# A change to a kernel

A Trainium2 kernel in raw Bass for eight cores. Each change is traced through the code before it is run; then its result is given, and at the end why.

## The inputs

From the reference program:

~~~python
D_MODEL = 1024
BATCH = 8
SEQ = 2048
DEPTH = 1
GRID_W = 64
NA_HEADS = 8
NA_HEAD_DIM = 64
NA_WIN_ROWS = 8
NA_WIN_COLS = 16
DIFF_HEADS = 4
DIFF_QK_DIM = 64
DIFF_V_DIM = 2 * DIFF_QK_DIM
Q_BLOCK = 128
MEM_TOKENS = 256
MEM_HEADS = 4
MEM_HEAD_DIM = 128
D_FF = 2816
N_BRANCH = 3
NORM_EPS = 1e-6
NA_WIDTH = NA_HEADS * NA_HEAD_DIM
DIFF_QK_WIDTH = DIFF_HEADS * 2 * DIFF_QK_DIM
DIFF_V_WIDTH = DIFF_HEADS * DIFF_V_DIM
MEM_WIDTH = MEM_HEADS * MEM_HEAD_DIM
IN_WIDTH = 3 * NA_WIDTH + 2 * DIFF_QK_WIDTH + DIFF_V_WIDTH + MEM_WIDTH
def setup_inputs(seed: int = 0) -> dict:
    key = jax.random.key(seed)
    ks = jax.random.split(key, 32)
    f32 = jnp.float32
    nrm = lambda k, shape, scale: jax.random.normal(k, shape, f32) * scale
    gain = lambda k, shape: 1.0 + 0.05 * jax.random.normal(k, shape, f32)
    L, D = DEPTH, D_MODEL
    return {
        "x": jax.random.normal(ks[0], (BATCH, SEQ, D), f32),
        "mem": jax.random.normal(ks[1], (BATCH, MEM_TOKENS, D), f32),
        "ffn1_norm": gain(ks[2], (L, D)),
        "ffn1_w_gate": nrm(ks[3], (L, D, D_FF), D ** -0.5),
        "ffn1_w_up": nrm(ks[4], (L, D, D_FF), D ** -0.5),
        "ffn1_w_down": nrm(ks[5], (L, D_FF, D), D_FF ** -0.5),
        "mix_norm": gain(ks[6], (L, D)),
        "w_in": nrm(ks[7], (L, D, IN_WIDTH), D ** -0.5),
        "na_rpb": nrm(ks[8], (L, NA_HEADS, 2 * NA_WIN_ROWS - 1, 2 * NA_WIN_COLS - 1), 0.1),
        "diff_lambda_q1": nrm(ks[9], (L, DIFF_QK_DIM), 0.1),
        "diff_lambda_k1": nrm(ks[10], (L, DIFF_QK_DIM), 0.1),
        "diff_lambda_q2": nrm(ks[11], (L, DIFF_QK_DIM), 0.1),
        "diff_lambda_k2": nrm(ks[12], (L, DIFF_QK_DIM), 0.1),
        "diff_subln": gain(ks[13], (L, DIFF_V_DIM)),
        "mem_norm": gain(ks[14], (L, D)),
        "w_mem_kv": nrm(ks[15], (L, D, 2 * MEM_WIDTH), D ** -0.5),
        "w_gate": nrm(ks[16], (L, D, N_BRANCH * D), D ** -0.5),
        "b_gate": nrm(ks[17], (L, N_BRANCH * D), 0.01),
        "w_br_na": nrm(ks[18], (L, NA_WIDTH, D), NA_WIDTH ** -0.5),
        "w_br_diff": nrm(ks[19], (L, DIFF_V_WIDTH, D), DIFF_V_WIDTH ** -0.5),
        "w_br_mem": nrm(ks[20], (L, MEM_WIDTH, D), MEM_WIDTH ** -0.5),
        "w_out": nrm(ks[21], (L, D, D), D ** -0.5),
        "ffn2_norm": gain(ks[22], (L, D)),
        "ffn2_w_gate": nrm(ks[23], (L, D, D_FF), D ** -0.5),
        "ffn2_w_up": nrm(ks[24], (L, D, D_FF), D ** -0.5),
        "ffn2_w_down": nrm(ks[25], (L, D_FF, D), D_FF ** -0.5),
        "final_norm": gain(ks[26], (D,)),
    }
~~~

## The kernel

This version passes the check below. Parts that the changes do not touch are left out, as marked.

~~~python
import contextlib
import numpy as np
import concourse.bass as bass
import concourse.mybir as mybir
from concourse.bass_utils import run_bass_kernel_spmd
F32 = mybir.dt.float32
BF16 = mybir.dt.bfloat16
AF = mybir.ActivationFunctionType
ALU = mybir.AluOpType
S = 2048
D = 1024
NT = 16
KD = 8
# ... lines 14 to 16 left out
LAM_INIT = 0.2
SLOPES = [2.0 ** (-8.0 * (i + 1) / 4) for i in range(4)]
# ... lines 19 to 22 left out
SEMS = (
    ["xa0", "xa1", "xa2", "xa3", "x1", "x2", "x3", "par", "mwq", "ident", "mem", "wkv0", "wkv1", "nab", "wout", "gfin",
     "wsl0", "wsl1", "wm0", "wm1", "out0", "out1", "out2", "out3", "eps", "setup"]
    + [f"n{s}_{k}" for s in (1, 2, 3, 4) for k in ("ss", "ln", "rstd", "hb", "tr", "hT", "ob")]
# ... lines 27 to 37 stand in the diff
        return [(kt, 5 + 4 * t + kt) for kt in range(4)]
    if t >= 14:
        return [(kt, 13 + 4 * (t - 14) + (kt - 12)) for kt in range(12, 16)]
    return [(kt, kt - t + 2) for kt in range(t - 2, t + 3)]
# ... lines 42 to 47 left out
def build_nab(rpb):
    out = np.empty((8, 21, 128, 128), np.float32)
    idx = np.arange(128)
    for v, (t, kt) in enumerate(na_variant_reps()):
        qr = 2 * t + idx // 64
# ... lines 53 to 76 left out
def build_nc():
    nc = bass.Bass("TRN2", target_bir_lowering=False)
    def din(name, shape):
        return nc.dram_tensor(name, list(shape), F32, kind="ExternalInput").ap()
# ... lines 81 to 86 left out
    wgate_d = din("w_gate", [D, 3072])
    wbr_d = [din("w_br_mem", [512, D]), din("w_br_na", [512, D]), din("w_br_diff", [512, D])]
    wout_d = din("w_out", [D, D])
    NPAR = 441
# ... lines 91 to 94 left out
    qaug_d = din("qaug", [2, 4, 512])
    corr_d = din("corr", [128, 4, 128])
# ... lines 97 to 99 left out
    hT = nc.alloc_sbuf_tensor("hT", [128, KD, S], BF16)
    par = nc.alloc_sbuf_tensor("par", [128, NPAR], F32)
    identb = nc.alloc_sbuf_tensor("identb", [128, 128], BF16)
    stat = nc.alloc_sbuf_tensor("stat", [128, 64], F32)
    epsb = nc.alloc_sbuf_tensor("epsb", [128, 1], F32)
    RB = 110592
    R = nc.alloc_sbuf_tensor("R", [128, RB // 4], F32)
    def rv(off, nbytes, dt, pat=None, **kw):
        assert off % 4 == 0 and nbytes % 4 == 0 and off + nbytes <= RB
        v = R[:, off // 4:(off + nbytes) // 4]
        if dt is not F32:
            v = v.bitcast(dt)
        if pat:
            v = v.rearrange(pat, **kw)
        return v
    banks = [nc.alloc_psum_tensor("B%d" % i, [128, 512], F32) for i in range(3)]
    pairs = [nc.alloc_psum_tensor("P%d" % i, [128, 1024], F32) for i in range(2)]
    last_bank = nc.alloc_psum_tensor("B7", [128, 512], F32)
    def bk(i):
        if 3 <= i <= 6:
            return pairs[(i - 3) // 2][:, 512 * ((i - 3) % 2):512 * ((i - 3) % 2) + 512]
        return last_bank[:, :] if i == 7 else banks[i][:, :]
    def bkb(i):
        return bk(i).bitcast(BF16)
    def kpn(w2d):
        return w2d.rearrange("(k p) n -> p k n", p=128)
# ... lines 126 to 129 left out
    sublnc = stat[:, 37:38]
# ... lines 131 to 145 left out
    oT = rv(32768, 16384, BF16, "p (k n) -> p k n", k=4)
    junk_m = rv(86144, 2048, BF16)
    SB = 55296
    qT = rv(SB, 4096, BF16)
    nq = [rv(49152 + i * 8192, 4096, BF16) for i in range(2)]
    nk = [rv(53248 + i * 8192, 4096, BF16) for i in range(2)]
    notok = [rv(65536 + i * 256, 256, BF16) for i in range(8)]
    nw = [rv(67712 + i * 2048, 2048, BF16, "p (k n) -> p k n", k=KD) for i in range(3)]
    nE = [[rv(73856 + i * 2560 + hh * 1280, 1280, BF16) for hh in range(2)] for i in range(2)]
    nv = [rv(80000 + i * 4224, 4160, BF16, "p (t h c) -> p t h c", t=NT, h=2) for i in range(2)]
    nb = [rv(88448 + i * 10752, 10752, BF16) for i in range(2)]
    nbt = [b.rearrange("p (h v q) -> p h v q", h=2, v=21) for b in nb]
    wsl = [[rv(SB + 12416 + s * 6144 + i * 2048, 2048, BF16, "p (k n) -> p k n", k=KD) for i in range(3)]
# ... lines 159 to 168 left out
    wkvs = [rv(off, 8192, BF16, "p (k n) -> p k n", k=KD) for off in (40960, 32768)]
    wmq = [rv(24576 + h * 2048, 2048, BF16, "p (k n) -> p k n", k=KD) for h in range(4)]
    mv = rv(65536, 2112, BF16, "p (t h c) -> p t h c", t=2, h=4)
    mq = [rv(49152 + h * 4096, 4096, BF16) for h in range(4)]
# ... lines 173 to 191 stand in the diff
    with contextlib.ExitStack() as es:
        sm = {n: es.enter_context(nc.semaphore(n)) for n in SEMS}
        block = es.enter_context(nc.Block())
# ... lines 195 to 199 left out
        def inverse_root(e, s, t0, nt, nth):
            e.activation(out=tmps[t0 // 4][:, t0 % 4:t0 % 4 + nt], in_=ss[:, t0:t0 + nt], func=AF.Ln, scale=1.0 / D,
                         bias=epsb[:, 0:1])._wait_ge(sm[f"n{s}_ss"], t0 + nt).then_inc(sm[f"n{s}_ln"], 1)
# ... lines 203 to 248 left out
        def dve_norm_tile(e, s, t, gcol):
            e.tensor_tensor(
# ... lines 251 to 253 left out
                op=ALU.mult)._wait_ge(sm[f"n{s}_tr"], t + 1).then_inc(sm[f"n{s}_hT"], 1)
# ... lines 255 to 263 left out
        def pool_ffn_pair(e, s, wg_d, wu_d, pi):
            sl = pi % 3
            if pi >= 3:
                e.wait_ge(sm[f"f{s}_up"], pair_done(pi - 3))
            e.dma_start(out=wgs[s][sl], in_=kpn(wg_d[:, pi * 256:(pi + 1) * 256])).then_inc(sm[f"f{s}_w{sl}"], 16)
            e.dma_start(out=wus[s][sl], in_=kpn(wu_d[:, pi * 256:(pi + 1) * 256])).then_inc(sm[f"f{s}_w{sl}"], 16)
        def pool_ffn_down(e, s, wd_d, gi):
# ... lines 271 to 274 left out
            elif s == 2:
                e.wait_ge(sm["wo_p"], 32)
# ... lines 277 to 284 left out
        def pe_ffn(e, s):
            for gi, grp in enumerate(GROUPS):
                ncg, c0, u0 = 2 * len(grp), 2 * grp[0], units_before(gi)
                for i, (cl, n) in enumerate(ffn_units(gi)):
                    u = u0 + i
                    pi, cc = grp[cl // 2], cl % 2
                    sl = pi % 3
                    pg, pu = bk(u % 2), bk(2 + u % 2)
                    if n == 0 and cc == 0:
                        e.wait_ge(sm[f"f{s}_w{sl}"], 32 * (pi // 3 + 1))
                    if u == 0 and s == 2:
                        e.wait_ge(sm["wo_x"], 32)
# ... lines 297 to 379 left out
        def act_mem_norm(e, i):
# ... lines 381 to 387 left out
            if i == 2:
                e.activation(out=tmps[0][:, 0:2], in_=ssm, func=AF.Ln, scale=1.0 / D,
                             bias=epsb[:, 0:1])._wait_ge(sm["m_ss"], 2).then_inc(sm["m_ln"], 1)
# ... lines 391 to 425 left out
        def pool_memkv(e):
# ... lines 427 to 433 left out
            e.dma_start(out=wkvs[1], in_=kpn(wkv_d[:, 512:1024])).then_inc(sm["wkv1"], 16)
# ... lines 435 to 462 left out
        def pe_mem(e):
            def project(i):
                h, n = i // 4, i % 4
                for k in range(KD):
                    ins = e.matmul(bk(2 if i in (1, 3) else 7), lhsT=wmq[h][:, k, :], rhs=hT[:, k, n * 512:(n + 1) * 512],
                                   start=(k == 0), stop=(k == KD - 1))
                    if k == 0 and i >= 2:
                        ins._wait_ge(sm["m_q"], i - 1 if i < 4 else i)
                ins.then_inc(sm["m_qp"], 1)
# ... lines 472 to 492 left out
            def turned(i):
                if i:
                    e.wait_ge(sm["m_oT"], i)
                for j in range(4):
                    ins = e.transpose(out=bkb(2)[:, j * 128:(j + 1) * 128], in_=mo[i % 2][:, j, :],
                                      identity=identb[:])
                    if j == 0:
                        ins._wait_ge(sm["m_on"], 2 * i + 2)
                ins.then_inc(sm["m_ot"], 1)
# ... lines 502 to 530 left out
        def dve_mem(e):
            def turned(i):
                e.tensor_copy(out=oT[:, i // 4, (i % 4) * 512:(i % 4 + 1) * 512], in_=bkb(2)[:, 0:512]
                              )._wait_ge(sm["m_ot"], i + 1).then_inc(sm["m_oT"], 1)
            for i in range(16):
# ... lines 536 to 549 left out
                if i:
                    turned(i - 1)
            turned(15)
        def pool_merge(e, b, c):
            sl = c % 2
# ... lines 555 to 569 stand in the diff
                ins.then_inc(sm["g_gp"], 1)
# ... lines 571 to 577 stand in the diff
                ins.then_inc(sm["g_yp"], 1)
            gate(0)
            for i in range(32):
                if i + 1 < 32:
                    gate(i + 1)
                if i == 0:
                    branch_ready()
                output(i)
        def act_merge(e, b):
            for i in range(32):
# ... lines 588 to 590 left out
                e.activation(out=sigs[b][i % 2], in_=bk(3 + i % 3), func=AF.Sigmoid, bias=par[:, bcol:bcol + 1]
                             )._wait_ge(sm["g_gp"], 32 * b + i + 1).then_inc(sm["g_sig"], 1)
        def dve_merge(e, b):
            for i in range(32):
                c, n = i // 4, i % 4
                mslice = mergedT[:, c, n * 512:(n + 1) * 512]
                e.wait_ge(sm["g_yp"], 32 * b + i + 1)
                e.tensor_tensor(out=tts[b][i % 2] if b else mslice, in0=bk(i % 3), in1=sigs[b][i % 2], op=ALU.mult
                                )._wait_ge(sm["g_sig"], 32 * b + i + 1).then_inc(sm["g_y"], 1)
# ... lines 600 to 623 stand in the diff
                e.wait_ge(sm["a_mul"], 32 * (hp - 1))
# ... lines 625 to 669 stand in the diff
                kt0, _, w = window(i)
# ... lines 671 to 677 stand in the diff
                        ins = e.matmul(bk(i % 2)[:, hh * 65:(hh + 1) * 65], lhsT=nE[i % 2][hh][:, c * 128:(c + 1) * 128],
                                       rhs=nv[hp % 2][:, kt0 + c, hh, :], start=(hh == 0 and c == 0), stop=(c == w - 1),
                                       skip_group_check=True)
# ... lines 681 to 708 stand in the diff
                w = window(i)[2]
                for hh in range(2):
                    if hh == 0:
# ... lines 712 to 740 stand in the diff
                if i % 16 == 0 and hh == 0:
                    e.wait_ge(sm["a_bias"], 8 * (hp + 1))
                E = nE[i % 2][hh][:, 0:128 * w]
                e.tensor_tensor(out=E, in0=E, in1=nbt[hp % 2][:, hh, v0:v0 + w, :].rearrange("p v q -> p (v q)"), op=ALU.mult
                                )._wait_ge(sm["a_exp"], 2 * i + hh + 1).then_inc(sm["a_mul"], 1)
            def normed(i):
                o2 = bk(i % 2)[:, 0:130].rearrange("p (h c) -> p h c", h=2)
                rc = stat[:, 44 + 2 * (i % 2):46 + 2 * (i % 2)]
                if i >= 2:
# ... lines 750 to 774 stand in the diff
                    JOB[kind, blk] = nj
                    nj += 1
        JOB["T", 16] = nj
        def load_df_w(e, h):
            li = 8 + h
            if h >= 2:
                e.wait_ge(sm["d_job"], JOB["q", 4 * h - 6] + 1)
            for i, c0 in enumerate((O_DQ, O_DK, O_DV)):
                e.dma_start(out=wsl[li % 2][i], in_=kpn(win_d[:, c0 + h * 128:c0 + (h + 1) * 128])
                            ).then_inc(sm[f"wsl{li % 2}"], 16)
        def load_df_aug(e, h):
            if h >= 2:
# ... lines 787 to 803 stand in the diff
        def pe_df(e):
            def q_mm(bank, blk, k):
                return e.matmul(bank, lhsT=wsl[(blk // 4) % 2][0][:, k, :],
                                rhs=hT[:, k, (blk % 4) * 512:(blk % 4 + 1) * 512], start=(k == 0), stop=(k == KD - 1))
            def k_mm(bank, h, n, k):
                return e.matmul(bank, lhsT=wsl[h % 2][1][:, k, :], rhs=hT[:, k, n * 512:(n + 1) * 512],
                                start=(k == 0), stop=(k == KD - 1))
            def v_mm(bank, h, g, tt, k):
# ... lines 812 to 836 stand in the diff
                if kt == 0:
                    e.wait_ge(sm["d_qr"], blk + 1)
                    if n == 0:
                        e.wait_ge(sm[f"d_aug{h % 2}"], 32 * (h // 2 + 1))
# ... lines 841 to 847 stand in the diff
                    ql, qr = dq[blk % 2][m]
                    if kt // 4 != n:
                        ins = e.matmul(ps, lhsT=kk, rhs=ql if kt // 4 < n else qr, start=True, stop=True)
                    else:
                        c = 128 * jj
                        if jj:
                            e.matmul(ps[:, 0:c], lhsT=kk, rhs=qr[:, 0:c], start=True, stop=True)
                        e.matmul(ps[:, c:512], lhsT=kk, rhs=ql[:, c:512], start=True, stop=False)
                        ins = e.matmul(ps[:, c:c + 128], lhsT=identb[:], rhs=corr[:, h, :], start=False, stop=True)
                ins.then_inc(sm["d_s"], 1)
            def values(U):
# ... lines 859 to 865 stand in the diff
                for a in range(8):
                    j, m = a // 2, a % 2
                    ins = e.matmul(banks[a // 3][:, (a % 3) * 129:(a % 3) * 129 + 129],
                                   lhsT=dE[U % 3][:, m * 512 + j * 128:m * 512 + j * 128 + 128],
                                   rhs=dv[h % 2][:, kt, 0:129], start=(kt == 0 and a % 3 == 0), stop=(kt == NT - 1),
# ... lines 871 to 875 left out
            def job_q(blk, ks):
                for k in ks:
                    ins = q_mm(bk(7), blk + 1, k)
                    if k == 0:
                        ins._wait_ge(sm["d_free"], JOB["q", blk])
                    if k == KD - 1:
                        ins.then_inc(sm["d_job"], 1)
            def job_k(blk, ks):
                for k in ks:
                    ins = k_mm(bk(7), blk // 4 + 1, blk % 4, k)
                    if k == 0:
                        ins._wait_ge(sm["d_free"], JOB["k", blk])
                    if k == KD - 1:
                        ins.then_inc(sm["d_job"], 1)
            def job_v(blk, halves):
                for i in halves:
                    for k in range(4 * (i % 2), 4 * (i % 2) + 4):
                        ins = v_mm(bk(7), blk // 4 + 1, blk % 4, i // 2, k)
                        if i == 0 and k == 0:
                            ins._wait_ge(sm["d_free"], JOB["v", blk])
                if 7 in halves:
                    ins.then_inc(sm["d_job"], 1)
            def job_t(blk):
                e.wait_ge(sm["d_wn"], blk)
                e.wait_ge(sm["d_free"], JOB["T", blk])
                for j in range(4):
                    ins = e.transpose(out=bkb(7)[:, j * 128:(j + 1) * 128], in_=wn[:, j * 128:(j + 1) * 128],
                                      identity=identb[:])
                ins.then_inc(sm["d_job"], 1)
            def jobs(U):
# ... lines 906 to 908 left out
                if blk < 12 and 5 <= kt <= 8:
                    if kt == 5 and blk % 4 == 0:
                        e.wait_ge(sm[f"wsl{(blk // 4 + 1) % 2}"], 48 * ((blk // 4 + 1) // 2 + 1))
                    job_v(blk, [2 * (kt - 5), 2 * (kt - 5) + 1])
                if blk < 12 and 10 <= kt <= 13:
# ... lines 914 to 920 stand in the diff
                e.wait_ge(sm["d_exp"], U + 1)
                if U + 2 < 256:
                    scores(U + 2)
                values(U)
                jobs(U)
            job_t(16)
        def act_df(e):
# ... lines 928 to 932 left out
            for U in range(256):
                blk, kt = U // 16, U % 16
                e.activation(out=dE[U % 3], in_=pairs[U % 2][:, :], func=AF.Exp,
                             bias=-SLOPES[blk // 4] * 512.0 * abs(kt // 4 - blk % 4)
                             )._wait_ge(sm["d_s"], U + 1).then_inc(sm["d_exp"], 1)
# ... lines 938 to 951 stand in the diff
                e.tensor_copy(out=dk[h % 2][0][0:64, c], in_=bank[0:64, :])._wait_ge(sm["d_job"], job + 1)
                e.tensor_copy(out=dk[h % 2][1][64:128, c], in_=bank[64:128, :]).then_inc(sm["d_free"], 1)
            def free_v(bank, h, g, job):
                e.tensor_copy(out=dv[h % 2][:, 4 * g:4 * g + 4, 0:128], in_=bank.rearrange("p (t c) -> p t c", t=4)
                              )._wait_ge(sm["d_job"], job + 1).then_inc(sm["d_free"], 1)
            def free_q(bank, blk, job):
                for m in range(2):
                    r = slice(64 * m, 64 * m + 64)
                    ins = e.tensor_scalar(out=dq[blk % 2][m][0][r, :], in0=bank[r, :], scalar1=0.125, scalar2=None,
                                          op0=ALU.mult)
                    if m == 0:
                        ins._wait_ge(sm["d_job"], job + 1)
                ins.then_inc(sm["d_free"], 1)
                for m in range(2):
                    r = slice(64 * m, 64 * m + 64)
                    ins = e.tensor_copy(out=dq[blk % 2][m][1][r, :], in_=dq[blk % 2][m][0][r, :]
                                        )._wait_ge(sm["d_free"], job + 1)
                ins.then_inc(sm["d_qr"], 1)
# ... lines 970 to 987 left out
            def normed(blk):
                e.tensor_tensor(out=wn.rearrange("p (j c) -> p j c", j=4), in0=dA[:, :, 0, 0:128],
                                in1=drs.unsqueeze(2).to_broadcast([128, 4, 128]), op=ALU.mult
                                )._wait_ge(sm["d_rs"], blk).then_inc(sm["d_wn"], 1)
            def free_t(blk):
# ... lines 993 to 1008 stand in the diff
                if blk < 15:
                    free_q(bk(7), blk + 1, JOB["q", blk])
                if blk < 12:
                    free_v(bk(7), blk // 4 + 1, blk % 4, JOB["v", blk])
# ... lines 1013 to 1029 left out
        def dve_final(e, t):
# ... lines 1031 to 1034 left out
            e.scalar_tensor_tensor(out=outb[t % 4], in0=xs[:, t, :], scalar=rstd[:, t:t + 1], in1=gfin,
                                   op0=ALU.mult, op1=ALU.mult)._wait_ge(sm["n4_rstd"], t + 1).then_inc(sm["n4_ob"], 1)
        def pe_out(e):
            e.wait_ge(sm["wout"], 16)
            for i in range(32):
                t, j = i // 2, i % 2
                if i >= 4:
                    e.wait_ge(sm["wo_x"], i - 3)
                elif i == 0:
                    e.wait_ge(sm["g_sig"], 96)
                elif i >= 2:
                    e.wait_ge(sm["g_y"], 93 + i)
                if t % 4 == 0 and j == 0:
                    e.wait_ge(sm["g_m"], 61 + t // 4)
# ... lines 1049 to 1052 left out
                ins.then_inc(sm["wo_p"], 1)
                if j and t >= 4:
                    pe_norm_tile(e, 3, t - 4)
        def dve_out(e):
            for i in range(32):
                t, j = i // 2, i % 2
                xt = xs[:, t, j * 512:(j + 1) * 512]
                e.tensor_tensor(out=xt, in0=bk(4 + i % 4) if i % 4 < 2 else bk(i % 4 - 2), in1=xt, op=ALU.add
                                )._wait_ge(sm["wo_p"], i + 1).then_inc(sm["wo_x"], 1)
                if j and t >= 4:
                    dve_norm_tile(e, 3, t - 4, 16)
        def pe(e):
            e.wait_ge(sm["ident"], 16)
            for t in range(4):
                pe_norm_tile(e, 1, t)
            pe_ffn(e, 1)
            pe_memkv(e)
# ... lines 1070 to 1076 stand in the diff
            pe_ffn(e, 2)
        def act(e):
            e.wait_ge(sm["eps"], 1)
            act_norm_first(e)
# ... lines 1081 to 1090 left out
            for t in range(NT):
                act_norm_tile(e, 3, t, lambda t: e.wait_ge(sm["wo_x"], 2 * t + 2))
            act_ffn(e, 2)
            act_final(e)
        def dve(e):
            e.memset(epsb[:], EPS).then_inc(sm["eps"], 1)
            e.wait_ge(sm["par"], 16)
            for t in range(4):
                dve_norm_tile(e, 1, t, 0)
            dve_ffn(e, 1)
            for t in range(12, 16):
                dve_norm_tile(e, 2, t, 8)
            dve_memkv(e)
# ... lines 1104 to 1110 stand in the diff
            dve_out(e)
            dve_ffn(e, 2)
            for t in range(13, 16):
                dve_final(e, t)
        def pool(e):
            e.dma_start(out=identb[:], in_=ident_d[:, :]).then_inc(sm["ident"], 16)
# ... lines 1117 to 1124 left out
                if c == 3:
                    load_na_bias(e, 1)
            for hp in range(1, 4):
# ... lines 1128 to 1144 stand in the diff
            pool_merge(e, 2, 1)
            e.wait_ge(sm["d_job"], JOB["T", 16] + 1)
            e.dma_start(out=wout, in_=kpn(wout_d[:, :])).then_inc(sm["wout"], 16)
# ... lines 1148 to 1150 left out
        def sp(e):
            e.dma_start(out=par[:], in_=par_d[:, :]).then_inc(sm["par"], 16)
# ... lines 1153 to 1160 left out
            e.wait_ge(sm["wo_p"], 32)
# ... lines 1162 to 1174 left out
def kernel(x, mem, ffn1_norm, ffn1_w_gate, ffn1_w_up, ffn1_w_down, mix_norm, w_in, na_rpb,
# ... lines 1176 to 1183 left out
    par = np.concatenate([
# ... lines 1185 to 1187 left out
    par = np.ascontiguousarray(par, dtype=np.float32)
# ... lines 1189 to 1209 left out
~~~

## The check

Each version is built for the chip and then run in the instruction-level simulator with its race detector on. The run must end, and the outputs must be finite and agree with the reference within bounds. A version can fail by a data race, a semaphore race, a deadlock, NaN or inf, wrong values, a read of memory that it has not written, or a refusal by the build. The simulator fills memory that was never written with NaN and refuses most reads of bytes that still belong to an earlier tile. The race detector takes semaphore waits and drains, with what follows from them, as order. Queue order serves between TensorE's matmuls and transposes, except in the row-tile case below; on another engine it does not order a compute instruction's write after an earlier compute instruction's read, whatever the distance. It also counts as data races, when nothing orders them, two engines on one PSUM bank and 32-partition quadrant, reads included; two matmuls from different row tiles of one tiling mode into one bank and quadrant; and two Pool instructions in which different Q7 cores both read or both write the same 16 partitions, the cores being counted from each operand's start partition. A wait on an engine's compute instruction covers its earlier compute instructions. Most reads of SBUF or PSUM bytes last written under another tensor's name are refused, padding included.

## Change 1, to the kernel above

~~~diff
--- before.py
+++ after.py
@@ -27,11 +27,11 @@
     + [f"f{s}_{k}" for s in (1, 2) for k in ("w0", "w1", "w2", "wd0", "wd1", "gate", "up", "silu", "glu", "down", "x")]
     + [f"m_{k}" for k in ("ss", "ln", "rstd", "nb", "tr", "nT", "k", "mk", "vp", "mv", "one",
                           "qp", "q", "s", "exp", "pv", "rc", "on", "ot", "oT")]
-    + [f"a_{k}" for k in ("w0", "w1", "w2", "one", "job", "free", "bias", "s", "exp", "mul", "pv", "rc", "on")]
-    + [f"d_{k}" for k in ("zero", "one", "con", "aug0", "aug1", "job", "free", "qr", "s", "exp", "acc", "raw", "rc", "w",
+    + [f"a_{k}" for k in ("w0", "w1", "w2", "one", "job", "free", "bias", "s", "exp", "mul", "pv", "rc", "on", "oT")]
+    + [f"d_{k}" for k in ("zero", "zero0", "con", "con1", "aug0", "aug1", "job", "free", "qr", "s", "exp", "acc", "raw", "rc", "w",
                           "ms", "ln", "rs", "wn", "oT")]
     + [f"g_{k}" for k in ("yp", "gp", "sig", "y", "m")]
-    + ["lam", "lamx", "wo_p", "wo_x"]
+    + ["subln", "lam", "lamx", "wo_p", "wo_x"]
 )
 def na_key_tiles(t):
     if t <= 1:
@@ -173,19 +173,22 @@
     mE = [rv(80000 + i * 2048, 2048, BF16) for i in range(2)]
     mo = [rv(85120 + i * 1024, 1024, BF16, "p (j c) -> p j c", j=4) for i in range(2)]
     mrc = [stat[:, 4 * i:4 * i + 4] for i in range(2)]
-    wbrs = [rv(49152 + i * 1024, 1024, BF16, "p (k n) -> p k n", k=4) for i in range(2)]
-    wgts = [rv(51200 + i * 2048, 2048, BF16, "p (k n) -> p k n", k=KD) for i in range(2)]
+    wmo = [49152, 92544, 49152]
+    wbrs = [[rv(o + i * 1024, 1024, BF16, "p (k n) -> p k n", k=4) for i in range(2)] for o in wmo]
+    wgts = [[rv(o + 2048 + i * 2048, 2048, BF16, "p (k n) -> p k n", k=KD) for i in range(2)] for o in wmo]
     sigs = [[rv(off + i * 2048, 2048, F32) for i in range(2)] for off in (55296, 55296, 71680)]
     tts = [[rv(off + i * 2048, 2048, F32) for i in range(2)] for off in (59392, 59392, 75776)]
     dk = [[rv(49152 + (2 * b + m) * 4096, 4096, BF16) for m in range(2)] for b in range(2)]
     wn = rv(65536, 1024, BF16)
     corr = rv(66560, 1024, BF16, "p (h q) -> p h q", h=4)
     dv = [rv(80000 + b * 4224, 4224, BF16, "p (t c) -> p t c", t=NT) for b in range(2)]
-    dE = [rv(off, 2048, BF16) for off in (88448, 90496, 106912)]
-    dq = [[[rv(92544 + ((b * 2 + m) * 2 + v) * 1024, 1024, BF16) for v in range(2)] for m in range(2)] for b in range(2)]
-    dAf = rv(100736, 4128, F32)
+    dqo = [88448, 98688]
+    dqa = [rv(o, 4096, BF16) for o in dqo]
+    dq = [[[rv(o + (2 * m + v) * 1024, 1024, BF16) for v in range(2)] for m in range(2)] for o in dqo]
+    dE = [rv(92544 + i * 2048, 2048, BF16) for i in range(3)]
+    dAf = rv(102784, 4128, F32)
     dA = dAf.rearrange("p (j m c) -> p j m c", j=4, m=2)
-    dsq = rv(104864, 2048, F32, "p (j c) -> p j c", j=4)
+    dsq = rv(106912, 2048, F32, "p (j c) -> p j c", j=4)
     drc = stat[:, 0:8].rearrange("p (j m) -> p j m", j=4)
     dms, dln, drs = stat[:, 8:12], stat[:, 12:16], stat[:, 16:20]
     wout = rv(SB, 16384, BF16, "p (k n) -> p k n", k=KD)
@@ -555,15 +558,15 @@
             if c >= 2:
                 e.wait_ge(sm["g_yp"], 32 * b + 4 * (c - 1))
             g0 = GIDX[b] * 1024 + c * 128
-            e.dma_start(out=wgts[sl], in_=kpn(wgate_d[:, g0:g0 + 128])).then_inc(sm[f"wm{sl}"], 16)
-            e.dma_start(out=wbrs[sl], in_=kpn(wbr_d[b][:, c * 128:(c + 1) * 128])).then_inc(sm[f"wm{sl}"], 16)
+            e.dma_start(out=wgts[b][sl], in_=kpn(wgate_d[:, g0:g0 + 128])).then_inc(sm[f"wm{sl}"], 16)
+            e.dma_start(out=wbrs[b][sl], in_=kpn(wbr_d[b][:, c * 128:(c + 1) * 128])).then_inc(sm[f"wm{sl}"], 16)
         def pe_merge(e, b, branch_ready):
             def gate(i):
                 c, n = i // 4, i % 4
                 if n == 0:
                     e.wait_ge(sm[f"wm{c % 2}"], 32 * (4 * b + c // 2 + 1))
                 for k in range(KD):
-                    ins = e.matmul(bk(3 + i % 3), lhsT=wgts[c % 2][:, k, :], rhs=hT[:, k, n * 512:(n + 1) * 512],
+                    ins = e.matmul(bk(3 + i % 3), lhsT=wgts[b][c % 2][:, k, :], rhs=hT[:, k, n * 512:(n + 1) * 512],
                                    start=(k == 0), stop=(k == KD - 1))
                     if k == 0 and i >= 3:
                         ins._wait_ge(sm["g_sig"], 32 * b + i - 2)
@@ -571,7 +574,7 @@
             def output(i):
                 c, n = i // 4, i % 4
                 for k in range(4):
-                    ins = e.matmul(bk(i % 3), lhsT=wbrs[c % 2][:, k, :], rhs=oT[:, k, n * 512:(n + 1) * 512],
+                    ins = e.matmul(bk(i % 3), lhsT=wbrs[b][c % 2][:, k, :], rhs=oT[:, k, n * 512:(n + 1) * 512],
                                    start=(k == 0), stop=(k == 3))
                     if k == 0 and i >= 3:
                         ins._wait_ge(sm["g_y"], 32 * b + i - 2)
@@ -600,24 +603,18 @@
                 if b:
                     e.tensor_tensor(out=mslice, in0=tts[b][i % 2], in1=mslice, op=ALU.add
                                     )._wait_ge(sm["g_y"], 32 * b + i + 1).then_inc(sm["g_m"], 1)
-        NAJ = {("p", 0, i): i for i in range(12)}
-        NAT = {}
-        for i in range(64):
-            hp, t = i // 16, i % 16
-            if t % 4 != 1 and hp < 3:
-                NAT[i] = ("p", hp + 1, t - (t + 2) // 4)
-            elif t % 4 == 1 and i > 1:
-                NAT[i] = ("T", (i - 5) // 4, 0)
-            if i in NAT:
-                NAJ[NAT[i]] = len(NAJ)
-        NAJ["T", 15, 0] = len(NAJ)
+        def pieces(i):
+            t = i % 16
+            if i < 48:
+                return [(12 + i // 16 * 12 + c // 8, c % 8) for c in range(6 * t, 6 * t + 6)]
+            return [(48 + c // 8, c % 8) for c in range(9 * t // 2, 9 * (t + 1) // 2)]
         def window(i):
             kts = na_key_tiles(i % 16)
             return kts[0][0], kts[0][1], len(kts)
         def load_na_w(e, hp):
             for i, c0 in enumerate((O_NQ, O_NK, O_NV)):
                 if hp:
-                    e.wait_ge(sm["a_job"], NAJ["p", hp - 1, 4 * i + 3] + 1)
+                    e.wait_ge(sm["a_job"], 12 * (hp - 1) + 4 * i + 4)
                 e.dma_start(out=nw[i], in_=kpn(win_d[:, c0 + hp * 128:c0 + (hp + 1) * 128])).then_inc(sm[f"a_w{i}"], 16)
         def load_na_bias(e, hp):
             if hp >= 2:
@@ -625,45 +622,53 @@
             e.dma_start(out=nbt[hp % 2], in_=nab_d[2 * hp:2 * hp + 2].rearrange("h v k q -> k h v q")
                         ).then_inc(sm["nab"], 16)
         def pe_na(e):
-            def bank(job):
-                return bk((7, 2)[job % 2])
-            def project(hp, p, job):
-                w, n = p // 4, p % 4
-                if n == 0:
-                    e.wait_ge(sm[f"a_w{w}"], 16 * (hp + 1))
-                if job >= 2:
-                    e.wait_ge(sm["a_free"], job - 1)
+            def piece(job, p):
+                bank = bk((7, 2)[job % 2])
+                hp, w, n = job // 12, job % 12 // 4, job % 4
+                if job < 48:
+                    wt, wsem, wcount = nw[w], f"a_w{w}", 16 * (hp + 1)
+                else:
+                    w = (1, 2, 0)[(job - 48) // 4]
+                    wt, wsem, wcount = wsl[0][w], "wsl0", 48
+                if p == 0 and n == 0:
+                    e.wait_ge(sm[wsem], wcount)
                 if w < 2:
-                    for k in range(KD):
-                        ins = e.matmul(bank(job), lhsT=nw[w][:, k, :], rhs=hT[:, k, n * 512:(n + 1) * 512],
-                                       start=(k == 0), stop=(k == KD - 1))
+                    ins = e.matmul(bank, lhsT=wt[:, p, :], rhs=hT[:, p, n * 512:(n + 1) * 512], start=(p == 0), stop=(p == 7))
+                    if p == 0 and job >= 2:
+                        ins._wait_ge(sm["a_free"], job - 1)
                 else:
-                    for tt in range(4):
-                        t = 4 * n + tt
-                        for k in range(KD):
-                            ins = e.matmul(bank(job)[:, tt * 128:(tt + 1) * 128], lhsT=hT[:, k, t * 128:(t + 1) * 128],
-                                           rhs=nw[2][:, k, :], start=(k == 0), stop=(k == KD - 1))
-                ins.then_inc(sm["a_job"], 1)
-            def turned(g, job):
-                e.wait_ge(sm["a_free"], job - 1)
-                e.wait_ge(sm["a_on"], 4 * g + 4)
+                    t = 4 * n + p // 2
+                    for k in range(4 * (p % 2), 4 * (p % 2) + 4):
+                        ins = e.matmul(bank[:, (p // 2) * 128:(p // 2 + 1) * 128], lhsT=hT[:, k, t * 128:(t + 1) * 128],
+                                       rhs=wt[:, k, :], start=(k == 0), stop=(k == KD - 1))
+                        if p == 0 and k == 0 and job >= 2:
+                            ins._wait_ge(sm["a_free"], job - 1)
+                if p == 7:
+                    ins.then_inc(sm["a_job"], 1)
+            def turned(g):
                 for j in range(4):
-                    ins = e.transpose(out=bank(job).bitcast(BF16)[:, j * 128:(j + 1) * 128], in_=notok[4 * (g % 2) + j],
-                                      identity=identb[:])
-                ins.then_inc(sm["a_job"], 1)
+                    ins = e.transpose(out=pairs[0][:, 768:1024].bitcast(BF16)[:, j * 128:(j + 1) * 128],
+                                      in_=notok[4 * (g % 2) + j], identity=identb[:])
+                    if j == 0:
+                        ins._wait_ge(sm["a_on"], 4 * g + 4)
+                return ins
             def scores(i):
                 hp, t = i // 16, i % 16
                 kt0, _, w = window(i)
                 if t == 0:
-                    e.wait_ge(sm["a_free"], NAJ["p", hp, 7] + 1)
-                if i:
-                    e.wait_ge(sm["a_exp"], 2 * i)
+                    e.wait_ge(sm["a_free"], 12 * hp + 8)
+                if i % 4 == 3 and i >= 7:
+                    e.wait_ge(sm["a_oT"], (i - 7) // 4 + (1 if i > 7 else 0))
                 for c in range(w):
                     kt = kt0 + c
                     for hh in range(2):
                         r = slice(64 * hh, 64 * hh + 64)
                         ins = e.matmul(pairs[hh][:, c * 128:(c + 1) * 128], lhsT=nk[hp % 2][r, kt * 128:(kt + 1) * 128],
                                        rhs=nq[hp % 2][r, t * 128:(t + 1) * 128], start=True, stop=True)
+                        if i and c == 0 and hh == 0:
+                            ins._wait_ge(sm["a_exp"], 2 * i)
+                if i % 4 == 2 and i >= 6:
+                    ins = turned(i // 4 - 1)
                 ins.then_inc(sm["a_s"], 1)
             def values(i):
                 hp = i // 16
@@ -671,7 +676,7 @@
                 if i >= 2:
                     e.wait_ge(sm["a_on"], i - 1)
                 if i % 16 == 0:
-                    e.wait_ge(sm["a_free"], NAJ["p", hp, 11] + 1)
+                    e.wait_ge(sm["a_free"], 12 * hp + 12)
                     e.wait_ge(sm["a_one"], 2)
                 for hh in range(2):
                     for c in range(w):
@@ -681,28 +686,30 @@
                         if c == 0:
                             ins._wait_ge(sm["a_mul"], 2 * i + hh + 1)
                 ins.then_inc(sm["a_pv"], 1)
-            for p in range(12):
-                if p == 1:
+            for job in range(12):
+                if job == 1:
                     e.wait_ge(sm["g_y"], 30)
-                project(0, p, p)
+                for p in range(8):
+                    piece(job, p)
             e.wait_ge(sm["g_sig"], 32)
             scores(0)
             for i in range(64):
                 if i < 63:
                     scores(i + 1)
-                if i in NAT:
-                    kind, a, p = NAT[i]
-                    if kind == "p":
-                        project(a, p, NAJ[NAT[i]])
-                    else:
-                        turned(a, NAJ[NAT[i]])
+                for job, p in pieces(i):
+                    piece(job, p)
                 values(i)
-            turned(15, NAJ["T", 15, 0])
+            e.wait_ge(sm["a_exp"], 128)
+            e.wait_ge(sm["a_oT"], 15)
+            turned(15).then_inc(sm["a_s"], 1)
         def act_na(e):
             def bias(hp, c0, c1):
                 if c0 == 0:
                     e.wait_ge(sm["nab"], 16 * (hp + 1))
                 e.activation(out=nb[hp % 2][:, c0:c1], in_=nb[hp % 2][:, c0:c1], func=AF.Exp).then_inc(sm["a_bias"], 1)
+            def turned(g):
+                e.activation(out=oT[:, g // 4, (g % 4) * 512:(g % 4 + 1) * 512],
+                             in_=pairs[0][:, 768:1024].bitcast(BF16), func=AF.Copy).then_inc(sm["a_oT"], 1)
             for c in range(8):
                 bias(0, 672 * c, 672 * c + 672)
             for i in range(64):
@@ -712,29 +719,52 @@
                         e.wait_ge(sm["a_s"], i + 1)
                     e.activation(out=nE[i % 2][hh][:, 0:128 * w], in_=pairs[hh][:, 0:128 * w], func=AF.Exp
                                  ).then_inc(sm["a_exp"], 1)
+                if i % 4 == 2 and i >= 6:
+                    turned(i // 4 - 1)
                 if i < 48 and i % 16 >= 8:
                     c = i % 16 - 8
                     bias(i // 16 + 1, 672 * c, 672 * c + 672)
+            e.wait_ge(sm["a_s"], 65)
+            turned(15)
         def dve_na(e):
-            def bank(job):
-                return bk((7, 2)[job % 2])
-            def free(kind, hp, p):
-                job = NAJ[kind, hp, p]
-                if kind == "T":
-                    e.tensor_copy(out=oT[:, hp // 4, (hp % 4) * 512:(hp % 4 + 1) * 512],
-                                  in_=bank(job).bitcast(BF16)[:, 0:512]
+            def free(job):
+                bank = bk((7, 2)[job % 2])
+                hp, w, n = job // 12, job % 12 // 4, job % 4
+                c = slice(n * 512, (n + 1) * 512)
+                if job >= 48:
+                    free_diff(bank, job)
+                elif w == 0:
+                    e.tensor_scalar(out=nq[hp % 2][:, c], in0=bank, scalar1=0.125, scalar2=None, op0=ALU.mult
+                                    )._wait_ge(sm["a_job"], job + 1).then_inc(sm["a_free"], 1)
+                elif w == 1:
+                    e.tensor_copy(out=nk[hp % 2][:, c], in_=bank)._wait_ge(sm["a_job"], job + 1).then_inc(sm["a_free"], 1)
+                else:
+                    e.tensor_copy(out=nv[hp % 2][:, 4 * n:4 * n + 4, :, 0:64],
+                                  in_=bank.rearrange("p (t h c) -> p t h c", t=4, h=2)
                                   )._wait_ge(sm["a_job"], job + 1).then_inc(sm["a_free"], 1)
-                elif p < 4:
-                    e.tensor_scalar(out=nq[hp % 2][:, p * 512:(p + 1) * 512], in0=bank(job), scalar1=0.125, scalar2=None,
-                                    op0=ALU.mult)._wait_ge(sm["a_job"], job + 1).then_inc(sm["a_free"], 1)
-                elif p < 8:
-                    e.tensor_copy(out=nk[hp % 2][:, (p - 4) * 512:(p - 3) * 512], in_=bank(job)
+            def free_diff(bank, job):
+                w, n = (job - 48) // 4, job % 4
+                c = slice(n * 512, (n + 1) * 512)
+                if job == 48:
+                    e.wait_ge(sm["d_zero0"], 4)
+                if w == 0:
+                    e.tensor_copy(out=dk[0][0][0:64, c], in_=bank[0:64, :])._wait_ge(sm["a_job"], job + 1)
+                    e.tensor_copy(out=dk[0][1][64:128, c], in_=bank[64:128, :]).then_inc(sm["a_free"], 1)
+                elif w == 1:
+                    e.tensor_copy(out=dv[0][:, 4 * n:4 * n + 4, 0:128], in_=bank.rearrange("p (t c) -> p t c", t=4)
                                   )._wait_ge(sm["a_job"], job + 1).then_inc(sm["a_free"], 1)
                 else:
-                    g = p - 8
-                    e.tensor_copy(out=nv[hp % 2][:, 4 * g:4 * g + 4, :, 0:64],
-                                  in_=bank(job).rearrange("p (t h c) -> p t h c", t=4, h=2)
-                                  )._wait_ge(sm["a_job"], job + 1).then_inc(sm["a_free"], 1)
+                    for m in range(2):
+                        r = slice(64 * m, 64 * m + 64)
+                        ins = e.tensor_scalar(out=dq[0][m][0][r, :], in0=bank[r, :], scalar1=0.125, scalar2=None,
+                                              op0=ALU.mult)
+                        if m == 0:
+                            ins._wait_ge(sm["a_job"], job + 1)
+                    ins.then_inc(sm["a_free"], 1)
+                    for m in range(2):
+                        r = slice(64 * m, 64 * m + 64)
+                        ins = e.tensor_copy(out=dq[0][m][1][r, :], in_=dq[0][m][0][r, :])._wait_ge(sm["a_free"], job + 1)
+                    ins.then_inc(sm["d_qr"], 1)
             def weighted(i, hh):
                 hp = i // 16
                 _, v0, w = window(i)
@@ -750,25 +780,25 @@
                     e.wait_ge(sm["a_on"], i - 1)
                 e.reciprocal(out=rc, in_=o2[:, :, 64])._wait_ge(sm["a_pv"], i + 1).then_inc(sm["a_rc"], 1)
                 if i >= 8:
-                    e.wait_ge(sm["a_job"], NAJ["T", i // 4 - 2, 0] + 1)
+                    e.wait_ge(sm["a_s"], 4 * (i // 4 - 2) + 7)
                 e.tensor_tensor(out=notok[i % 8].rearrange("p (h c) -> p h c", h=2), in0=o2[:, :, 0:64],
                                 in1=rc.unsqueeze(2).to_broadcast([128, 2, 64]), op=ALU.mult
                                 )._wait_ge(sm["a_rc"], i + 1).then_inc(sm["a_on"], 1)
             e.wait_ge(sm["g_y"], 32)
             for b in range(2):
                 e.memset(nv[b][:, :, :, 64:65], 1.0).then_inc(sm["a_one"], 1)
-            for p in range(12):
-                free("p", 0, p)
+            for job in range(12):
+                free(job)
             for i in range(65):
                 if i < 64:
                     weighted(i, 0)
                     weighted(i, 1)
                 if i:
+                    for job, p in pieces(i - 1):
+                        if p == 7:
+                            free(job)
                     normed(i - 1)
-                    if i - 1 in NAT:
-                        free(*NAT[i - 1])
-            free("T", 15, 0)
-        JOB, nj = {}, 9
+        JOB, nj = {}, 0
         for blk in range(16):
             for kind in ("q", "v", "k", "T"):
                 if (kind == "q" and blk < 15) or (kind in ("v", "k") and blk < 12) or (kind == "T" and blk):
@@ -787,17 +817,17 @@
                 e.wait_ge(sm["d_acc"], 12 * (h - 1))
             e.dma_start(out=dk[h % 2][0][64:68, :], in_=kaug_d[h]).then_inc(sm[f"d_aug{h % 2}"], 16)
             e.dma_start(out=dk[h % 2][1][0:4, :], in_=kaug_d[h]).then_inc(sm[f"d_aug{h % 2}"], 16)
-        def load_df_con(e):
-            e.dma_start(out=corr, in_=corr_d).then_inc(sm["d_con"], 16)
-            e.wait_ge(sm["d_zero"], 2)
-            for b in range(2):
-                for v in range(2):
-                    e.dma_start(out=dq[b][0][v][64:68, :], in_=qaug_d[v]).then_inc(sm["d_con"], 16)
-                    e.dma_start(out=dq[b][1][v][0:4, :], in_=qaug_d[v]).then_inc(sm["d_con"], 16)
+        def df_zero(e, b):
+            e.memset(dk[b][0][64:128, :], 0.0).then_inc(sm["d_zero0" if b == 0 else "d_zero"], 1)
+            e.memset(dk[b][1][0:64, :], 0.0).then_inc(sm["d_zero0" if b == 0 else "d_zero"], 1)
+            e.memset(dqa[b], 0.0).then_inc(sm["d_zero0" if b == 0 else "d_zero"], 1)
+            e.memset(dv[b][:, :, 128:129], 1.0).then_inc(sm["d_zero0" if b == 0 else "d_zero"], 1)
+        def load_df_con(e, b):
+            for v in range(2):
+                e.dma_start(out=dq[b][0][v][64:68, :], in_=qaug_d[v]).then_inc(sm[f"d_con{b or ''}"], 16)
+                e.dma_start(out=dq[b][1][v][0:4, :], in_=qaug_d[v]).then_inc(sm[f"d_con{b or ''}"], 16)
+            load_df_aug(e, b)
         def pool_df(e):
-            e.wait_ge(sm["d_zero"], 6)
-            load_df_aug(e, 0)
-            load_df_aug(e, 1)
             for h in range(2, 4):
                 load_df_w(e, h)
                 load_df_aug(e, h)
@@ -812,25 +842,6 @@
                 t = 4 * g + tt
                 return e.matmul(bank[:, tt * 128:(tt + 1) * 128], lhsT=hT[:, k, t * 128:(t + 1) * 128],
                                 rhs=wsl[h % 2][2][:, k, :], start=(k == 0), stop=(k == KD - 1))
-            def first_head():
-                e.wait_ge(sm["wsl0"], 48)
-                e.wait_ge(sm["g_sig"], 64)
-                for n in range(4):
-                    for k in range(KD):
-                        ins = k_mm(bk(3 + n), 0, n, k)
-                    ins.then_inc(sm["d_job"], 1)
-                for g in range(4):
-                    for tt in range(4):
-                        for k in range(KD):
-                            ins = v_mm(bk(3 + (4 + g) % 5), 0, g, tt, k)
-                            if g and tt == 0 and k == 0:
-                                ins._wait_ge(sm["d_free"], g)
-                    ins.then_inc(sm["d_job"], 1)
-                for k in range(KD):
-                    ins = q_mm(bk(6), 0, k)
-                    if k == 0:
-                        ins._wait_ge(sm["d_free"], 4)
-                ins.then_inc(sm["d_job"], 1)
             def scores(U):
                 blk, kt = U // 16, U % 16
                 h, n, jj = blk // 4, blk % 4, kt % 4
@@ -841,7 +852,11 @@
                         if h:
                             e.wait_ge(sm["d_free"], JOB["k", blk - 1] + 1)
                 if U == 0:
-                    e.wait_ge(sm["d_con"], 144)
+                    e.wait_ge(sm["d_con"], 80)
+                    e.wait_ge(sm["a_free"], 57)
+                    e.wait_ge(sm["g_sig"], 64)
+                if U == 16:
+                    e.wait_ge(sm["d_con1"], 64)
                 for m in range(2):
                     ps = pairs[U % 2][:, 512 * m:512 * m + 512]
                     kk = dk[h % 2][m][:, kt * 128:(kt + 1) * 128]
@@ -859,7 +874,6 @@
                 blk, kt = U // 16, U % 16
                 h = blk // 4
                 if U == 0:
-                    e.wait_ge(sm["d_one"], 2)
                     e.wait_ge(sm["g_y"], 64)
                 if kt == 0 and blk % 4 == 0 and h:
                     e.wait_ge(sm["d_free"], JOB["v", blk - 1] + 1)
@@ -914,7 +928,6 @@
                     job_k(blk, [2 * (kt - 10), 2 * (kt - 10) + 1])
                 if blk and kt == 15:
                     job_t(blk)
-            first_head()
             scores(0)
             scores(1)
             for U in range(256):
@@ -938,14 +951,6 @@
                 if blk and kt == 6:
                     block_end(blk)
             block_end(16)
-        def dve_df_con(e):
-            e.wait_ge(sm["a_mul"], 128)
-            e.wait_ge(sm["lam"], 5)
-            e.memset(rv(92544, 8192, BF16), 0.0).then_inc(sm["d_zero"], 1)
-            e.tensor_scalar(out=sublnc, in0=par[:, 440:441], scalar1=1.0 - LAM_INIT, scalar2=None, op0=ALU.mult
-                            ).then_inc(sm["d_zero"], 1)
-            for b in range(2):
-                e.memset(dv[b][:, :, 128:129], 1.0).then_inc(sm["d_one"], 1)
         def dve_df(e):
             def free_k(bank, h, n, job):
                 c = slice(n * 512, (n + 1) * 512)
@@ -993,16 +998,11 @@
                 h, n = (blk - 1) // 4, (blk - 1) % 4
                 e.tensor_scalar(out=oT[:, h, n * 512:(n + 1) * 512], in0=bkb(7)[:, 0:512], scalar1=sublnc, scalar2=None,
                                 op0=ALU.mult)._wait_ge(sm["d_job"], JOB["T", blk] + 1).then_inc(sm["d_free"], 1)
-            e.wait_ge(sm["g_yp"], 64)
-            e.wait_ge(sm["g_m"], 32)
-            for b in range(2):
-                e.memset(dk[b][0][64:128, :], 0.0).then_inc(sm["d_zero"], 1)
-                e.memset(dk[b][1][0:64, :], 0.0).then_inc(sm["d_zero"], 1)
-            for n in range(4):
-                free_k(bk(3 + n), 0, n, n)
-            for g in range(4):
-                free_v(bk(3 + (4 + g) % 5), 0, g, 4 + g)
-            free_q(bk(6), 0, 8)
+            e.tensor_scalar(out=sublnc, in0=par[:, 440:441], scalar1=1.0 - LAM_INIT, scalar2=None, op0=ALU.mult
+                            ).then_inc(sm["subln"], 1)
+            e.wait_ge(sm["lam"], 5)
+            e.wait_ge(sm["d_zero"], 4)
+            e.wait_ge(sm["subln"], 1)
             for blk in range(16):
                 if blk:
                     block_end(blk)
@@ -1070,7 +1070,7 @@
             pe_mem(e)
             pe_merge(e, 0, lambda: e.wait_ge(sm["m_oT"], 16))
             pe_na(e)
-            pe_merge(e, 1, lambda: e.wait_ge(sm["a_free"], NAJ["T", 15, 0] + 1))
+            pe_merge(e, 1, lambda: e.wait_ge(sm["a_oT"], 16))
             pe_df(e)
             pe_merge(e, 2, lambda: e.wait_ge(sm["d_free"], JOB["T", 16] + 1))
             pe_out(e)
@@ -1104,7 +1104,6 @@
             dve_mem(e)
             dve_merge(e, 0)
             dve_na(e)
-            dve_df_con(e)
             dve_merge(e, 1)
             dve_df(e)
             dve_merge(e, 2)
@@ -1128,17 +1127,24 @@
                 load_na_w(e, hp)
                 if hp >= 2:
                     load_na_bias(e, hp)
-            e.wait_ge(sm["a_s"], 48)
+            e.wait_ge(sm["a_job"], 48)
+            load_df_w(e, 0)
+            e.wait_ge(sm["a_pv"], 48)
+            e.wait_ge(sm["a_mul"], 96)
+            df_zero(e, 0)
             pool_merge(e, 1, 0)
             pool_merge(e, 1, 1)
-            e.wait_ge(sm["a_job"], NAJ["p", 3, 11] + 1)
-            load_df_w(e, 0)
+            e.wait_ge(sm["d_zero0"], 4)
+            load_df_con(e, 0)
+            e.wait_ge(sm["g_gp"], 33)
+            df_zero(e, 1)
+            e.dma_start(out=corr, in_=corr_d).then_inc(sm["d_con"], 16)
+            load_df_w(e, 1)
             for c in range(2, KD):
                 pool_merge(e, 1, c)
-                if c == 2:
-                    load_df_con(e)
                 if c == 4:
-                    load_df_w(e, 1)
+                    e.wait_ge(sm["d_zero"], 4)
+                    load_df_con(e, 1)
             pool_df(e)
             e.wait_ge(sm["d_acc"], 36)
             pool_merge(e, 2, 0)
~~~

### Trace

1. Hunks in order.
 - SEMS: adds `a_oT`, `d_zero0`, `d_con1`, `subln`; drops `a_one`'s sibling `d_one`.
 - Layout: `wbrs`/`wgts` become per-branch at `wmo = [49152, 92544, 49152]`; `dq` goes to 88448 and 98688, `dE` to 92544, `dAf` to 102784, `dsq` to 106912. `sigs`, `tts`, `dk`, `wn`, `corr`, `dv` are unchanged context lines.
 - `pool_merge`/`pe_merge`: index the new buffers by b.
 - `pieces`, `piece`: projections cut into eighths; jobs 48..56 are the first diff head, through banks 7 and 2.
 - `turned`: transposes go to `pairs[0][:, 768:1024]`, read by ACT, counted by `a_oT`.
 - `act_na`, `dve_na`: copies moved accordingly; `free_diff` fills `dk[0]`, `dv[0]`, `dq[0]`.
 - `df_zero`, `load_df_con(b)`: Pool memsets and DMAs split by buffer.
 - `first_head`, `dve_df_con` removed; waits on `d_con`, `d_con1`, `a_free` 57 added.
 - The Pool sequence reordered.

2. Do the pieces count out? For i < 48, six pieces each: 288 = 36 jobs of 8, jobs 12..47. For t = 0 of hp 3, pieces 0..3; t = 1, 4..8; t = 15, 67..71. That is 72 = 9 jobs, 48..56. `(1, 2, 0)[(job - 48) // 4]` gives k, v, then q for job 56. `a_free` reaches 57, the value waited for at U = 0. Closed.

3. Can the new waits deadlock? Job 48 needs `wsl0` 48; Pool issues `load_df_w(e, 0)` after `a_job` 48, reached at i = 47. DVE's `free(48)` waits `d_zero0` 4, and Pool needs `a_pv` 48 and `a_mul` 96. Job 48 ends at i = 49, so DVE meets it in iteration 50, after `normed(47)`; `values(47)` precedes `pieces(49)` on PE. No cycle. The removed block's `d_job` base of 9 goes with `nj = 0`. `d_con` sums four qaug DMAs at 64 plus corr 16 = 80; `d_con1` is 64. Closed.

4. `notok` reuse: `normed(8)` writes slot 0 after `a_s` ≥ 7. `scores(6)` is the seventh increment and its last instruction is the last transpose of `turned(0)`. At i = 12 it waits 11, which is scores(10) with `turned(1)`. Closed by `e.wait_ge(sm["a_s"], 4 * (i // 4 - 2) + 7)`.

5. The new PSUM place. `pairs[0]` is bk(3) (columns 0..511) and bk(4) (512..1023). `turned` fills columns 768..1023, in bk(4). `scores` writes columns c*128; a middle tile has w = 5, so c = 4 writes 512..639, also in bk(4). Does every such matmul follow ACT's read?
 ACT's order for i = 6: exp hh = 0, exp hh = 1 (raising `a_exp` to 14), then `turned(0)` reading bk(4) and raising `a_oT` to 1.
 PE's scores(7): its first matmul waits `a_exp` ≥ 2*7 = 14, met before ACT's `turned(0)`. The other guard is `e.wait_ge(sm["a_oT"], (i - 7) // 4 + (1 if i > 7 else 0))`. At i = 7: 0 + 0 = 0, satisfied at once. At i = 11: 1 + 1 = 2, correct since `turned(1)` is the second. At i = 15: 2 + 1 = 3, correct.
 So only i = 7 is short: it needs 1.

6. Does something else order scores(7) behind `turned(0)`? PE between scores(6) and scores(7) runs pieces of jobs 15 and 16 and values(5); these wait on `a_w1`, `a_free`, `a_mul` and `a_on`. Values(5) needs `a_mul` 12, which needs `a_exp` 12, before `turned(0)`. Nothing there follows ACT's copy. t = 7 has `na_key_tiles` (5..9), w = 5, so the fifth column group does write bk(4), all 128 partitions. ACT reads bk(4) on all 128 partitions. The Trainium skill's PSUM page states that a TensorE write and a ScalarE read on one bank and quadrant at once raise `PSUM_COLLISION`, and that disjoint columns do not help. A data race with certainty for the detector.

7. The layout. Does `dk` still avoid the merge buffers now that it is filled early? `dk[0][1]` is 53248..57344; `dk[1][0]` 57344..61440; `dk[1][1]` 61440..65536. `sigs[1]` is 55296..59392 and `tts[1]` 59392..63488, both used by merge 1.
 Ordered part: DVE writes `dk[0][1]` in jobs 48..51, then merge 1's ACT writes `sigs[1][0]` at 55296..57344, key columns 1024..2047 of `dk[0][1]`. Head 0's scores then read sigmoid bits as bf16: wrong values or non-finite ones.
 Unordered part: Pool waits `g_gp` 33 and runs `df_zero(e, 1)`, a memset of partitions 64..127 at 57344..61440. ACT's merge 1 at i = 1 waits `g_gp` 34 and writes `sigs[1][1]` at 57344..59392. PE's gate(1) takes the weights of c = 0, loaded before the memset, so 34 does not depend on it; ACT is given no wait on `d_zero` in the printed lines. Lines 588-590 are left out, but DVE waits for `d_zero` only in `dve_df`, after merge 1, and Pool only after `pool_merge(e, 1, 4)`, so the printed consumers of that count come too late. A second data race.

8. Remaining places, briefly. `df_zero(e, 0)`: `a_pv` 48 covers PE's reads of `nq[0]`, `nk[0]`, `nv[0]` for hp 2, and `a_mul` 96 covers DVE's reads of `nb[0]`; closed. `wgts[1]` at 92544..98688 lies in `nb[0]`, same guard. `dE` reuses it after merge 1 through `d_s`, which follows merge 1's matmuls on PE; closed. `load_df_w(e, 1)` over `nE` follows `g_gp` 33, which PE raises after all `values`; closed. `free_diff` copies `dq[0][m][1]` after waiting on `a_free` for its own writes; closed.

9. Ranking. The first met is scores(7) against ACT's `turned(0)` on bk(4), unguarded because the count evaluates to 0; it holds on every schedule. The race of Pool's memset with `sigs[1][1]`/`tts[1]`, and the overwritten `dk[0][1]`, come later, in merge 1. The forecast is a data race.

Verdict before the run: it fails with a data race (chance of passing: 3 in 100).

### Result

The version failed with a data race.

~~~text
PsumBankConflict: PSUM bank conflict (core 0): PE WRITE(P0) and the earlier Activation READ(P0) both use PSUM bank 4, partitions 0-31, and nothing orders them: the earlier instruction is Activation instruction #278 and engine PE is only synchronized with Activation instructions through #277.
Prior Instruction I-13937 : ACT Activation out=[dt.bfloat16@R_set+16384:[[55296, 128], [1, 512]]] in=[dt.bfloat16@P0_set+1536:[[2048, 128], [1, 512]], 0, 1, 0] func=ActivationFunctionType.Copy  update:S[a_oT]++1
Current Instruction I-4051 :  PE Matmult out=[dt.float32@P0_set+512:[[1024, 128], [1, 128]]] in=[dt.bfloat16@R_set+25472:[[55296, 64], [1, 128]], dt.bfloat16@R_set+27776:[[55296, 64], [1, 128]]] start_tensor_calc=True stop_tensor_calc=True tile_size=(64, 128) tile_position=(0, 0) 
~~~

## Trying a fix

Steps 5 and 6 found it: bank 4, Activation #278 `turned(0)`, PE synchronized through #277, `scores(7)` waiting for 0. `(i - 3) // 4` supplies 1. The last copy likewise precedes merge 1's `gate(1)`. Also mended: step 7's overlaps, and `df_zero`'s 64-partition memset against `dqa[b]` on other cores.

~~~diff
--- before.py
+++ after.py
@@ -177,6 +177,6 @@
     wbrs = [[rv(o + i * 1024, 1024, BF16, "p (k n) -> p k n", k=4) for i in range(2)] for o in wmo]
     wgts = [[rv(o + 2048 + i * 2048, 2048, BF16, "p (k n) -> p k n", k=KD) for i in range(2)] for o in wmo]
-    sigs = [[rv(off + i * 2048, 2048, F32) for i in range(2)] for off in (55296, 55296, 71680)]
-    tts = [[rv(off + i * 2048, 2048, F32) for i in range(2)] for off in (59392, 59392, 75776)]
+    sigs = [[rv(off + i * 2048, 2048, F32) for i in range(2)] for off in (55296, 57344, 71680)]
+    tts = [[rv(off + i * 2048, 2048, F32) for i in range(2)] for off in (59392, 61440, 75776)]
     dk = [[rv(49152 + (2 * b + m) * 4096, 4096, BF16) for m in range(2)] for b in range(2)]
     wn = rv(65536, 1024, BF16)
@@ -659,5 +659,5 @@
                     e.wait_ge(sm["a_free"], 12 * hp + 8)
                 if i % 4 == 3 and i >= 7:
-                    e.wait_ge(sm["a_oT"], (i - 7) // 4 + (1 if i > 7 else 0))
+                    e.wait_ge(sm["a_oT"], (i - 3) // 4)
                 for c in range(w):
                     kt = kt0 + c
@@ -703,4 +703,5 @@
             e.wait_ge(sm["a_oT"], 15)
             turned(15).then_inc(sm["a_s"], 1)
+            e.wait_ge(sm["a_oT"], 16)
         def act_na(e):
             def bias(hp, c0, c1):
@@ -819,6 +820,6 @@
             e.dma_start(out=dk[h % 2][1][0:4, :], in_=kaug_d[h]).then_inc(sm[f"d_aug{h % 2}"], 16)
         def df_zero(e, b):
-            e.memset(dk[b][0][64:128, :], 0.0).then_inc(sm["d_zero0" if b == 0 else "d_zero"], 1)
-            e.memset(dk[b][1][0:64, :], 0.0).then_inc(sm["d_zero0" if b == 0 else "d_zero"], 1)
+            e.memset(dk[b][0], 0.0).then_inc(sm["d_zero0" if b == 0 else "d_zero"], 1)
+            e.memset(dk[b][1], 0.0).then_inc(sm["d_zero0" if b == 0 else "d_zero"], 1)
             e.memset(dqa[b], 0.0).then_inc(sm["d_zero0" if b == 0 else "d_zero"], 1)
             e.memset(dv[b][:, :, 128:129], 1.0).then_inc(sm["d_zero0" if b == 0 else "d_zero"], 1)
@@ -1138,12 +1139,12 @@
             load_df_con(e, 0)
             e.wait_ge(sm["g_gp"], 33)
-            df_zero(e, 1)
             e.dma_start(out=corr, in_=corr_d).then_inc(sm["d_con"], 16)
             load_df_w(e, 1)
             for c in range(2, KD):
                 pool_merge(e, 1, c)
-                if c == 4:
-                    e.wait_ge(sm["d_zero"], 4)
-                    load_df_con(e, 1)
+            e.wait_ge(sm["g_m"], 32)
+            df_zero(e, 1)
+            e.wait_ge(sm["d_zero"], 4)
+            load_df_con(e, 1)
             pool_df(e)
             e.wait_ge(sm["d_acc"], 36)
~~~

The guard counts 1, 2, up to 15, and `a_oT` 16 precedes merge 1. `sigs[1]` and `tts[1]` fill exactly 57344 to 65536, the bytes of `dk[1]`, which Pool zeroes after `g_m` 32; DVE leaves merge 1 before it waits for `d_zero`, so no cycle forms. Memsets all start at partition 0, and DVE fills `dk` only after them. The risk is an overlap or a `stat` use in left-out lines that the first stop hid. Chance of passing: 70 in 100.

The patched version passed the check.

The pass bears out the guard: `(i - 3) // 4` cures the bank 4 fault. The mends to `gate(1)`, the buffers and the memsets were never run alone, and nothing was run on a chip. They give up overlap: `gate(0)`, which writes only bk(3), also waits for `a_oT` 16, and zeroing and constants of the second buffer wait for all of merge 1, although `dqa[1]` and `dv[1]` do not overlap `sigs[1]` or `tts[1]`.

## Why change 1 failed

The rule stands in the check's text and in the Trainium skill's PSUM page: a TensorE write and a ScalarE read may not meet in one bank and quadrant, even at disjoint columns. In the kernel before the change, the transposes went to bk(7) or bk(2), which `scores` never writes. DVE read them there, and `a_free` held back the next job in that bank.

A chip would be harmed whenever the two overlap in time: the page reports status 1004 and wrong data in colliding reads.

The trace in hindsight. Steps 5 and 6 decided it; the reported pair is theirs.

False, step 8: "`wgts[1]` at 92544..98688" starts at 94592; 92544 is `wbrs[1]`. Its "closed" for `df_zero(e, 0)` misses the Pool cores: `dk[0][0][64:128, :]` puts core 0 on partitions 64..79, where `dqa[0]` has core 4, with no wait between. In the patched version every memset of `df_zero` starts at partition 0 and covers all 128, so each core keeps its own partitions.

Missed: `gate(1)` of merge 1 writes bk(4) before `branch_ready()`, with nothing ordering it after ACT's `turned(15)` read. The patched version waits for `a_oT` 16 at the end of `pe_na`.

Step 7's faults stand in the code, but the failing run stopped before them. Step 7 leaned there on the unprinted lines 588-590. The failing run settles only the pair on bank 4.

To carry over. When a copy out of PSUM moves to another engine and shares a bank with later matmuls, evaluate the guard's formula at its first trip and include writes to other columns of that bank. Check also the next phase's first writes to that bank against the last copy.
